# Hybrid layer: gated linear recurrence and gated depthwise convolution, prefill plus decode

A Trainium2 kernel in Tile, and a series of changes to it. Each change is traced through the code, then its result is given.

The kernel handles 1024 prompt tokens and 64 sample tokens as 1088 columns with channels on partitions. The fp32 operands of the input projection are split into a float32r high part and a low remainder, and three products per pair accumulate in PSUM banks, one bank per entry of `CHUNKS`. `project` streams split weights for one block of 128 output channels at a time; functions queued by `at` and convolution taps queued in `bg` are traced between its quarters, so vector, scalar and gpsimd work for earlier blocks runs beside the matmuls. The recurrence uses `tensor_tensor_scan`, the layer-norm statistics are gathered as running mean and squares over the eight channel blocks, and the gated results go through DRAM tiles `yd` to the output projection. Pools of tagged slots hold all tiles, and Tile orders every read and write and every reuse of a slot.

## The reference

~~~python
import jax, jax.numpy as jnp
from jax import lax
import numpy as np
D_MODEL = 2048
BATCH = 1
SEQ = 1024
DEPTH = 1
DEC_BATCH = 8
DEC_SEQ = 8
PAST_LEN = 8192
PAGE_SIZE = 128
D_MIX = D_MODEL
W_A = D_MIX // 2
W_B = D_MIX - W_A
N_HEADS_A = 8
HB_A = W_A // N_HEADS_A
N_GROUPS_B = 16
CONV_A = 4
CONV_B = 31
LRU_C = 8.0
D_IN = 2 * W_A + 3 * W_B
EPS = 1e-6
kernel_name = "hymba_style_rglru_conformer_conv_step"
def _rmsnorm(x, gain):
    x32 = x.astype(jnp.float32)
    return x32 * lax.rsqrt(jnp.mean(x32 * x32, axis=-1, keepdims=True) + EPS) * gain.astype(jnp.float32)
def _layernorm(x, gain, bias):
    mu = jnp.mean(x, axis=-1, keepdims=True)
    xc = x - mu
    var = jnp.mean(xc * xc, axis=-1, keepdims=True)
    return xc * lax.rsqrt(var + EPS) * gain.astype(jnp.float32) + bias.astype(jnp.float32)
def _dwconv_valid(x_pad, w, b):
    c = x_pad.shape[-1]
    out = lax.conv_general_dilated(
        x_pad, w.astype(jnp.float32)[:, None, :], window_strides=(1,), padding='VALID',
        dimension_numbers=('NWC', 'WIO', 'NWC'), feature_group_count=c)
    return out + b.astype(jnp.float32)
def _lru_combine(left, right):
    a1, b1 = left
    a2, b2 = right
    return a1 * a2, a2 * b1 + b2
def _layer(x, h0, buf_a, buf_b, norm_gain, w_in, conv_a_w, conv_a_b, gate_a_w, gate_a_b,
           gate_x_w, gate_x_b, lru_param, conv_b_w, conv_b_b, ln_b_gain, ln_b_bias, w_out):
    bsz, t = x.shape[0], x.shape[1]
    x32 = x.astype(jnp.float32)
    xn = _rmsnorm(x32, norm_gain)
    proj = jnp.einsum('btd,de->bte', xn, w_in.astype(jnp.float32))
    xa, ga, vb, gglu, gb = jnp.split(
        proj, [W_A, 2 * W_A, 2 * W_A + W_B, 2 * W_A + 2 * W_B], axis=-1)
    xa_pad = jnp.concatenate([buf_a.astype(jnp.float32), xa], axis=1)
    new_buf_a = xa_pad[:, -(CONV_A - 1):]
    xc = _dwconv_valid(xa_pad, conv_a_w, conv_a_b)
    xh = xc.reshape(bsz, t, N_HEADS_A, HB_A)
    r = jax.nn.sigmoid(jnp.einsum('bthi,hij->bthj', xh, gate_a_w.astype(jnp.float32))
                       .reshape(bsz, t, W_A) + gate_a_b.astype(jnp.float32))
    ig = jax.nn.sigmoid(jnp.einsum('bthi,hij->bthj', xh, gate_x_w.astype(jnp.float32))
                        .reshape(bsz, t, W_A) + gate_x_b.astype(jnp.float32))
    log_a = -LRU_C * r * jax.nn.softplus(-lru_param.astype(jnp.float32))
    a = jnp.exp(log_a)
    mult = jnp.sqrt(-jnp.expm1(2.0 * log_a))
    bterm = mult * (ig * xc)
    bterm = bterm.at[:, 0].add(a[:, 0] * h0.astype(jnp.float32))
    _, h = lax.associative_scan(_lru_combine, (a, bterm), axis=1)
    ya = h * jax.nn.silu(ga)
    u = vb * jax.nn.sigmoid(gglu)
    u_pad = jnp.concatenate([buf_b.astype(jnp.float32), u], axis=1)
    new_buf_b = u_pad[:, -(CONV_B - 1):]
    cb = _dwconv_valid(u_pad, conv_b_w, conv_b_b)
    cb = _layernorm(cb, ln_b_gain, ln_b_bias)
    yb = jax.nn.silu(cb) * jax.nn.silu(gb)
    y = jnp.einsum('bte,ed->btd', jnp.concatenate([ya, yb], axis=-1), w_out.astype(jnp.float32))
    return x32 + y, h[:, -1], new_buf_a, new_buf_b
def setup_inputs(seed: int = 0) -> dict:
    key = jax.random.key(seed)
    ks = jax.random.split(key, 24)
    f = jnp.float32
    nrm = lambda k, s, sc: jax.random.normal(k, s, f) * sc
    a_base = jax.random.uniform(ks[12], (DEPTH, W_A), f, 0.9, 0.999)
    return {
        "x_prompt": nrm(ks[0], (BATCH, SEQ, D_MODEL), 1.0),
        "x_sample": nrm(ks[1], (DEC_BATCH, DEC_SEQ, D_MODEL), 1.0),
        "state_lru_h": nrm(ks[2], (DEPTH, DEC_BATCH, W_A), 0.5),
        "state_lru_conv": nrm(ks[3], (DEPTH, DEC_BATCH, CONV_A - 1, W_A), 0.5),
        "state_glu_conv": nrm(ks[4], (DEPTH, DEC_BATCH, CONV_B - 1, W_B), 0.5),
        "norm_gain": 1.0 + nrm(ks[5], (DEPTH, D_MODEL), 0.02),
        "w_in": nrm(ks[6], (DEPTH, D_MODEL, D_IN), D_MODEL ** -0.5),
        "conv_a_w": nrm(ks[7], (DEPTH, CONV_A, W_A), CONV_A ** -0.5),
        "conv_a_b": nrm(ks[8], (DEPTH, W_A), 0.01),
        "gate_a_w": nrm(ks[9], (DEPTH, N_HEADS_A, HB_A, HB_A), HB_A ** -0.5),
        "gate_a_b": nrm(ks[10], (DEPTH, W_A), 0.01),
        "gate_x_w": nrm(ks[11], (DEPTH, N_HEADS_A, HB_A, HB_A), HB_A ** -0.5),
        "gate_x_b": nrm(ks[13], (DEPTH, W_A), 0.01),
        "lru_param": jnp.log(a_base) - jnp.log1p(-a_base),
        "conv_b_w": nrm(ks[14], (DEPTH, CONV_B, W_B), CONV_B ** -0.5),
        "conv_b_b": nrm(ks[15], (DEPTH, W_B), 0.01),
        "ln_b_gain": 1.0 + nrm(ks[16], (DEPTH, W_B), 0.02),
        "ln_b_bias": nrm(ks[17], (DEPTH, W_B), 0.01),
        "w_out": nrm(ks[18], (DEPTH, D_MIX, D_MODEL), D_MIX ** -0.5),
        "final_gain": 1.0 + nrm(ks[19], (D_MODEL,), 0.02),
    }
def reference(x_prompt, x_sample, state_lru_h, state_lru_conv, state_glu_conv,
              norm_gain, w_in, conv_a_w, conv_a_b, gate_a_w, gate_a_b, gate_x_w, gate_x_b,
              lru_param, conv_b_w, conv_b_b, ln_b_gain, ln_b_bias, w_out, final_gain):
    bp = x_prompt.shape[0]
    sdt = state_lru_h.dtype
    hp = x_prompt.astype(jnp.float32)
    hs = x_sample.astype(jnp.float32)
    ph, pca, pcb, sh, sca, scb = [], [], [], [], [], []
    for l in range(DEPTH):
        w = (norm_gain[l], w_in[l], conv_a_w[l], conv_a_b[l], gate_a_w[l], gate_a_b[l],
             gate_x_w[l], gate_x_b[l], lru_param[l], conv_b_w[l], conv_b_b[l],
             ln_b_gain[l], ln_b_bias[l], w_out[l])
        hp, h_p, ca_p, cb_p = _layer(
            hp, jnp.zeros((bp, W_A), jnp.float32), jnp.zeros((bp, CONV_A - 1, W_A), jnp.float32),
            jnp.zeros((bp, CONV_B - 1, W_B), jnp.float32), *w)
        hs, h_s, ca_s, cb_s = _layer(hs, state_lru_h[l], state_lru_conv[l], state_glu_conv[l], *w)
        ph.append(h_p); pca.append(ca_p); pcb.append(cb_p)
        sh.append(h_s); sca.append(ca_s); scb.append(cb_s)
    y_prompt = _rmsnorm(hp, final_gain).astype(x_prompt.dtype)
    y_sample = _rmsnorm(hs, final_gain).astype(x_sample.dtype)
    new_lru_h_prompt = jnp.stack(ph).astype(sdt)
    new_lru_conv_prompt = jnp.stack(pca).astype(sdt)
    new_glu_conv_prompt = jnp.stack(pcb).astype(sdt)
    new_lru_h_sample = jnp.stack(sh).astype(sdt)
    new_lru_conv_sample = jnp.stack(sca).astype(sdt)
    new_glu_conv_sample = jnp.stack(scb).astype(sdt)
    return (y_prompt, y_sample, new_lru_h_prompt, new_lru_conv_prompt, new_glu_conv_prompt,
            new_lru_h_sample, new_lru_conv_sample, new_glu_conv_sample)
_drawn_inputs = setup_inputs
def setup_inputs(seed=0):
    import zlib
    import numpy as np
    out = dict(_drawn_inputs(seed))
    spreads = {}
    factors = {'gate_a_b': 26.595,
     'gate_x_b': 8.0,
     'conv_b_b': 8.0,
     'ln_b_gain': 25.063,
     'ln_b_bias': 48.103,
     'final_gain': 8.463}
    for name, (base, spread) in spreads.items():
        noise = np.random.default_rng([zlib.crc32(name.encode()), seed]).standard_normal(out[name].shape)
        drawn = base * np.exp(spread * noise) if base else spread * noise
        out[name] = __import__('jax').numpy.asarray(drawn.astype(out[name].dtype))
    for name, factor in factors.items():
        out[name] = (out[name] * factor).astype(out[name].dtype)
    return out
~~~

## The kernel

This version passes the check below.

~~~python
from contextlib import ExitStack
import concourse.bass as bass
import concourse.tile as tile
from concourse import mybir
from concourse._compat import with_exitstack
F32 = mybir.dt.float32
F32R = mybir.dt.float32r
AF = mybir.ActivationFunctionType
ALU = mybir.AluOpType
PSUM = bass.MemoryType.PSUM
DRAM = bass.MemoryType.DRAM
P = 128
D = 2048
NK = D // P
W = 1024
NC = W // P
SEQ = 1024
DB = 8
DS = 8
NS = DB * DS
T = SEQ + NS
NT = SEQ // P + 1
CA = 4
CB = 31
G0 = 512
G1 = T - G0
LRU_C = 8.0
EPS = 1e-6
A_CONV = (0, 1, 3)
A_GATE = (2, 4, 6)
WARM = 8
URGENT = 200
LATER = 400
LN_AT = (0, 4, 6)
TAPS = {"xa": 3, "ga": 1, "gg": 2, "vb": 2}
C_BW = 0
C_BB = C_BW + CB
C_LG = C_BB + 1
C_LB = C_LG + 1
C_AW = C_LB + 1
C_AB = C_AW + CA
C_RB = C_AB + 1
C_XB = C_RB + 1
C_LP = C_XB + 1
NPAR = C_LP + 1
CHUNKS = ((0, 512, 0, 0), (512, 288, 1, 0), (800, 288, 1, 288))
ACH = ((0, 364), (364, 364), (728, 360))
US = (CB - 1) + SEQ
UW = CB - 1 + DS
AS = (CA - 1) + SEQ
AW = CA - 1 + DS
@with_exitstack
def hybrid_layer_kernel(
    ctx: ExitStack,
    tc: tile.TileContext,
    xT: bass.AP,
    x: bass.AP,
    w_in: bass.AP,
    w_out: bass.AP,
    gates: bass.AP,
    par: bass.AP,
    ngain: bass.AP,
    fgain: bass.AP,
    st_h: bass.AP,
    st_a: bass.AP,
    st_b: bass.AP,
    y: bass.AP,
    o_hp: bass.AP,
    o_ap: bass.AP,
    o_bp: bass.AP,
    o_hs: bass.AP,
    o_as: bass.AP,
    o_bs: bass.AP,
):
    nc = tc.nc
    V, S, G, PE = nc.vector, nc.scalar, nc.gpsimd, nc.tensor
    cp = ctx.enter_context(tc.tile_pool(name="cp", bufs=1))
    xp = ctx.enter_context(tc.tile_pool(name="xp", bufs=1))
    wp = ctx.enter_context(tc.tile_pool(name="wp", bufs=3))
    dp = ctx.enter_context(tc.tile_pool(name="dp", bufs=1, space=DRAM))
    ps = ctx.enter_context(tc.tile_pool(name="ps", bufs=8, space=PSUM))
    def bank(name):
        return ps.tile([P, 512], F32, tag="bank", name=name)
    ng = cp.tile([P, NK], F32, name="ng")
    eps = cp.tile([P, 1], F32, name="eps")
    prm = cp.tile([P, NC, NPAR], F32, name="prm")
    sta = cp.tile([P, NC, DB * (CA - 1)], F32, name="sta")
    sth = cp.tile([P, NC, DB], F32, name="sth")
    sp_p = cp.tile([P, NC], F32, name="sp_p")
    sp_n = cp.tile([P, NC], F32, name="sp_n")
    stat = tc.tile_pool(name="stat", bufs=1)
    sp = stat.__enter__()
    rstd = sp.tile([P, T], F32, name="rstd")
    ssx = sp.tile([P, 2 * NT], F32, name="ssx")
    ones = sp.tile([P, T], F32, tag="wmq", name="ones", bufs=2)[:, :P]
    nc.scalar.dma_start(ng, ngain)
    G.memset(eps, EPS)
    G.memset(ones, 1.0)
    warm = cp.tile([P, 1], F32, name="warm")
    S.copy(warm, eps)
    ones_r = cp.tile([P, P], F32R, name="ones_r")
    S.copy(ones_r, ones)
    wb = bank("warm")
    for _ in range(WARM):
        PE.matmul(wb[:, :P], ones, ones, start=True, stop=True)
    def refine(r, v, t):
        V.tensor_tensor(t, r, r, ALU.mult)
        V.tensor_tensor(t, t, v, ALU.mult)
        V.tensor_scalar(t, t, -0.5, 1.5, ALU.mult, ALU.add)
        V.tensor_tensor(r, r, t, ALU.mult)
    order = []
    for i in range(NC):
        order += [("gg", i, 24 + i), ("vb", i, 16 + i), ("xa", i, i), ("ga", i, 8 + i)]
    order += [("gb", i, 32 + i) for i in range(NC)]
    NQ = 4
    KQ = NK // NQ
    units = [[(n, 2 * u + kk) for n in (0, 1) for kk in (0, 1)] for u in range(NK // 2)]
    units += [[(n, q * KQ + kk) for kk in range(KQ)] for n in range(2, len(order)) for q in range(NQ)]
    wsplit = {}
    def split_unit(g, between=None):
        if g >= len(units):
            return
        raw = wp.tile([P, KQ * P], F32, tag="wr", name=f"wr{g}", bufs=2)
        run = []
        for m, (n, k) in enumerate(units[g]):
            if run and run[-1][0] == n:
                run[-1][3] = k + 1
            else:
                run.append([n, m, k, k + 1])
        hi = wp.tile([P, KQ * P], F32R, tag="wh", name=f"wh{g}")
        lo = wp.tile([P, KQ * P], F32R, tag="wl", name=f"wl{g}")
        wsplit[g] = (hi, lo)
        def split(sl):
            with tc.high_priority(URGENT):
                S.copy(hi[:, sl], raw[:, sl])
                V.tensor_sub(lo[:, sl], raw[:, sl], hi[:, sl].bitcast(F32))
        for n, m, k0, k1 in run:
            sl = slice(m * P, (m + k1 - k0) * P)
            nc.sync.dma_start(raw[:, sl], w_in[order[n][2], :, k0 * P : k1 * P])
            if between is not None:
                split(sl)
                between()
                between = None
            elif g == 0:
                split(sl)
        if g > 0:
            split(slice(0, KQ * P))
    xs_ = []
    head = tc.tile_pool(name="head", bufs=4, reuse_waits="tile")
    hp = head.__enter__()
    def load_x(k):
        raw = hp.tile([P, T], F32, tag="xraw", name=f"xraw{k}")
        if k == 0:
            split_unit(0, lambda: nc.sync.dma_start(raw[:, :G0], xT[k, :, :G0]))
            nc.sync.dma_start(raw[:, G0:], xT[k, :, G0:])
        else:
            nc.sync.dma_start(raw, xT[k])
        h0 = xp.tile([P, G0], F32R, tag=f"h{k}", name=f"xh{k}")
        l0 = xp.tile([P, G0], F32R, tag=f"l{k}", name=f"xl{k}")
        g1 = xp.tile([P, 2 * G1], F32R, tag=f"g{k}", name=f"xg{k}")
        h1, l1 = g1[:, :G1], g1[:, G1:]
        for o, n, hi, lo in ((0, G0, h0, l0), (G0, G1, h1, l1)):
            S.activation(hi, raw[:, o : o + n], AF.Copy, scale=ng[:, k : k + 1])
            V.scalar_tensor_tensor(
                lo, raw[:, o : o + n], ng[:, k : k + 1], hi.bitcast(F32), ALU.mult, ALU.subtract
            )
        xs_.append(((h0, h1), (l0, l1)))
    def project_unit(g, pts):
        hi, lo = wsplit.pop(g)
        for m, (n, k) in enumerate(units[g]):
            ks = slice(m * P, (m + 1) * P)
            first, last = k == 0, k == NK - 1
            xh, xl = xs_[k]
            for src, w_t, fl, ll in ((xh, hi, first, False), (xl, hi, False, False), (xh, lo, False, last)):
                for c, (t0, tn, gr, go) in enumerate(CHUNKS):
                    PE.matmul(
                        pts[n][c][:, :tn], w_t[:, ks], src[gr][:, go : go + tn], start=fl, stop=ll
                    )
    yd = [dp.tile([P, T], F32, name=f"yd{k}") for k in range(NK)]
    cbd = [dp.tile([P, T], F32, name=f"cbd{i}") for i in range(NC)]
    rd = dp.tile([1, T], F32, name="rd")
    AHEAD = 2
    bg = []
    def pump(cnt):
        for _ in range(min(cnt, len(bg))):
            with tc.high_priority(-LATER):
                bg.pop(0)()
    pts0 = {n: [bank(f"pp{n}_{c}") for c in range(3)] for n in (0, 1)}
    load_x(0)
    load_x(1)
    split_unit(1)
    NH = NK // 2
    for u in range(NH):
        if u < NH - 1:
            load_x(2 * u + 2)
            load_x(2 * u + 3)
        else:
            nc.sync.dma_start(prm, par)
            nc.sync.dma_start(sta, st_a)
            nc.sync.dma_start(sth, st_h)
        split_unit(u + AHEAD)
        project_unit(u, pts0)
    def project(n, after):
        pts = {n: [bank(f"pp{n}_{c}") for c in range(3)]}
        for q in range(NQ):
            g = NH + (n - 2) * NQ + q
            split_unit(g + AHEAD)
            project_unit(g, pts)
            for f in hooks.pop((n, q), ()):
                f()
            pump(after)
        return pts[n]
    def softplus_consts():
        lp = prm[:, :, C_LP]
        e = cp.tile([P, NC], F32, name="sp_e")
        s = cp.tile([P, NC], F32, name="sp_s")
        s2 = cp.tile([P, NC], F32, name="sp_s2")
        V.tensor_scalar(e, lp, -1.0, None, ALU.mult)
        V.tensor_scalar(sp_n, e, 0.0, None, ALU.max)
        V.tensor_tensor(s, lp, e, ALU.min)
        S.activation(e, s, AF.Exp)
        V.tensor_scalar(s2, e, 2.0, None, ALU.add)
        V.reciprocal(s2, s2)
        V.tensor_tensor(s, e, s2, ALU.mult)
        V.tensor_tensor(s2, s, s, ALU.mult)
        V.tensor_scalar(e, s2, 1.0 / 17.0, 1.0 / 15.0, ALU.mult, ALU.add)
        for m in (13, 11, 9, 7, 5, 3):
            V.tensor_tensor(e, e, s2, ALU.mult)
            V.tensor_scalar(e, e, 1.0 / m, None, ALU.add)
        V.tensor_tensor(e, e, s2, ALU.mult)
        V.tensor_scalar(e, e, 1.0, None, ALU.add)
        V.tensor_tensor(e, e, s, ALU.mult)
        V.scalar_tensor_tensor(sp_p, e, 2.0, sp_n, ALU.mult, ALU.add)
        V.tensor_scalar(sp_n, sp_p, -LRU_C, None, ALU.mult)
        V.tensor_scalar(sp_p, sp_p, LRU_C, None, ALU.mult)
    hooks = {}
    def at(n, q, f):
        hooks.setdefault((n + q // NQ, q % NQ), []).append(f)
    def partition_sum(pt, src, c, name):
        t0, tn = ACH[c]
        hi, lo = tt(f"{name}h{c}", F32R), tt(f"{name}l{c}", F32R)
        S.copy(hi[:, :tn], src)
        V.tensor_sub(lo[:, :tn], src, hi[:, :tn].bitcast(F32))
        PE.matmul(pt[:, :tn], ones_r, hi[:, :tn], start=True, stop=False)
        PE.matmul(pt[:, :tn], ones_r, lo[:, :tn], start=False, stop=True)
    def square_x(n):
        t0, h = n // 2 * P, n % 2
        m = min(P, T - t0)
        if n % 4 < 2:
            xt = sp.tile([P, T], F32, tag="wmq", name=f"xt{n}", bufs=2)
        else:
            xt = full(*((("cb", f"xt{n}", 1), ("sg", f"xt{n}", 2))[n % 4 - 2]))
        if n < 2:
            G.tensor_copy(xt[:, :1], xs_[NK - 2 + n][0][0][:, :1].bitcast(F32))
        G.dma_start(xt[:m, : D // 2], x[t0 : t0 + m, h * (D // 2) : (h + 1) * (D // 2)])
        c = h * NT + n // 2
        S.activation(xt[:m, : D // 2], xt[:m, : D // 2], AF.Square, accum_out=ssx[:m, c : c + 1])
    def rms_stats():
        v, r, t = (sp.tile([P, NT], F32, name=f"rms{m}") for m in range(3))
        V.tensor_tensor(v, ssx[:, :NT], ssx[:, NT:], ALU.add)
        V.tensor_scalar(v, v, 1.0 / D, EPS, ALU.mult, ALU.add)
        S.activation(r, v, AF.Sqrt)
        V.reciprocal(r, r)
        refine(r, v, t)
        G.dma_start(rd[0, :SEQ].rearrange("(n p) -> p n", p=P), r[:, : NT - 1])
        G.dma_start(rd[0, SEQ:].rearrange("(n p) -> p n", p=NS), r[:NS, NT - 1 :])
        G.dma_start(rstd, rd.partition_broadcast(P))
    def full(tag, name, bufs):
        return ka.tile([P, T], F32, tag=tag, name=name, bufs=bufs)
    def tt(name, dt=F32):
        return kb.tile([P, 364], dt, tag="t", name=name, bufs=9)
    def col(c, i):
        return prm[:, i, c : c + 1]
    def scaled(sg, pts):
        for c, (t0, tn, _, _) in enumerate(CHUNKS):
            V.tensor_tensor(sg[:, t0 : t0 + tn], pts[c][:, :tn], rstd[:, t0 : t0 + tn], ALU.mult)
    def spans(dst, off, s0, sw):
        for c, (t0, tn, _, _) in enumerate(CHUNKS):
            pn = min(tn, SEQ - t0)
            yield c, slice(0, pn), slice(t0, t0 + pn), dst[:, off + t0 : off + t0 + pn], None
            if pn < tn:
                d = dst[:, s0 : s0 + DB * sw].rearrange("p (b s) -> p b s", s=sw)[:, :, off:]
                yield c, slice(pn, tn), slice(SEQ, T), d, DS
    def fold(ap, s):
        return ap if s is None else ap.rearrange("p (b s) -> p b s", s=s)
    def b_gate(sg):
        S.activation(sg, sg, AF.Sigmoid)
        V.tensor_tensor(sg, sg, rstd, ALU.mult)
    def u_buffer(i):
        u = kb.tile([P, US + DB * UW], F32, tag="u", name=f"u{i}")
        us = u[:, US:].rearrange("p (b s) -> p b s", s=UW)
        sb = kb.tile([P, DB * (CB - 1)], F32, tag="stb", name=f"stb{i}")
        nc.sync.dma_start(sb, st_b[i])
        G.memset(u[:, : CB - 1], 0.0)
        G.tensor_copy(us[:, :, : CB - 1], sb.rearrange("p (b s) -> p b s", s=CB - 1))
        return u, us
    def b_conv(i, u, us):
        G.dma_start(o_bp[i], u[:, SEQ : SEQ + CB - 1])
        G.dma_start(o_bs[i].rearrange("p (b s) -> p b s", s=CB - 1), us[:, :, DS:])
        cb = full("cb", f"cb{i}", 1)
        cs = cb[:, SEQ:].rearrange("p (b s) -> p b s", s=DS)
        def tap(j):
            w = col(C_BW + j, i)
            if j == 0:
                V.tensor_scalar(cb[:, :SEQ], u[:, :SEQ], w, col(C_BB, i), ALU.mult, ALU.add)
                V.tensor_scalar(cs, us[:, :, :DS], w, col(C_BB, i), ALU.mult, ALU.add)
            else:
                V.scalar_tensor_tensor(cb[:, :SEQ], u[:, j : j + SEQ], w, cb[:, :SEQ], ALU.mult, ALU.add)
                V.scalar_tensor_tensor(cs, us[:, :, j : j + DS], w, cs, ALU.mult, ALU.add)
        def stats():
            G.dma_start(cbd[i], cb)
            wm, wq = wmq
            if i == 0:
                S.copy(wm, cb)
                G.memset(wq, 0.0)
                return
            d = full("sg", f"wd{i}", 2)
            V.tensor_sub(d, cb, wm)
            V.scalar_tensor_tensor(wm, d, 1.0 / (i + 1), wm, ALU.mult, ALU.add)
            S.activation(d, d, AF.Square, scale=float((i / (i + 1.0)) ** 0.5))
            V.tensor_add(wq, wq, d)
        for j in range(CB):
            bg.append(lambda j=j: tap(j))
        bg.append(stats)
    def a_half(n, i, pts):
        xa = kb.tile([P, AS + DB * AW], F32, tag="xa", name=f"xa{i}")
        xs = xa[:, AS:].rearrange("p (b s) -> p b s", s=AW)
        G.memset(xa[:, : CA - 1], 0.0)
        G.tensor_copy(xs[:, :, : CA - 1], sta[:, i].rearrange("p (b s) -> p b s", s=CA - 1))
        for c, cs, tk, d, s in spans(xa, CA - 1, AS, AW):
            V.tensor_tensor(d, fold(pts[c][:, cs], s), fold(rstd[:, tk], s), ALU.mult)
        G.dma_start(o_ap[i], xa[:, SEQ : SEQ + CA - 1])
        G.dma_start(o_as[i].rearrange("p (b s) -> p b s", s=CA - 1), xs[:, :, DS:])
        gw = kb.tile([P, 2 * P], F32, tag="gw", name=f"gw{i}")
        nc.sync.dma_start(gw, gates[i])
        gh = kb.tile([P, 2 * P], F32R, tag="gh", name=f"gh{i}")
        gl = kb.tile([P, 2 * P], F32R, tag="gl", name=f"gl{i}")
        S.copy(gh, gw)
        V.tensor_sub(gl, gw, gh.bitcast(F32))
        out = []
        hs_ = []
        def conv(c):
            t0, tn = ACH[c]
            xc = tt(f"xc{i}_{c}")
            pn = min(tn, SEQ - t0)
            parts = [(xc[:, :pn], lambda j: xa[:, t0 + j : t0 + j + pn])]
            if pn < tn:
                parts.append((fold(xc[:, pn:tn], DS), lambda j: xs[:, :, j : j + DS]))
            for o, src in parts:
                V.tensor_scalar(o, src(0), col(C_AW, i), col(C_AB, i), ALU.mult, ALU.add)
                for j in range(1, CA):
                    V.scalar_tensor_tensor(o, src(j), col(C_AW + j, i), o, ALU.mult, ALU.add)
            ch = tt(f"ch{i}_{c}", F32R)
            cl = tt(f"cl{i}_{c}", F32R)
            S.copy(ch[:, :tn], xc[:, :tn])
            V.tensor_sub(cl[:, :tn], xc[:, :tn], ch[:, :tn].bitcast(F32))
            out.append((xc, ch, cl))
        for c in range(len(ACH)):
            at(n + 1, A_CONV[c], lambda c=c: conv(c))
            at(n + 1, A_GATE[c], lambda c=c: a_chunk(i, out[c], gh, gl, c, hs_))
    def a_chunk(i, xcs, gh, gl, c, hs_):
        t0, tn = ACH[c]
        xc, ch, cl = xcs
        pn = min(tn, SEQ - t0)
        pr, px = bank(f"pr{i}_{c}"), bank(f"px{i}_{c}")
        for pt, o in ((pr, 0), (px, P)):
            PE.matmul(pt[:, :tn], gh[:, o : o + P], ch[:, :tn], start=True, stop=False)
            PE.matmul(pt[:, :tn], gh[:, o : o + P], cl[:, :tn], start=False, stop=False)
            PE.matmul(pt[:, :tn], gl[:, o : o + P], ch[:, :tn], start=False, stop=True)
        r, ig, a, q, h = (tt(f"{nm}{i}_{c}") for nm in ("r", "ig", "a", "q", "h"))
        S.activation(r[:, :tn], pr[:, :tn], AF.Sigmoid, bias=col(C_RB, i))
        S.activation(ig[:, :tn], px[:, :tn], AF.Sigmoid, bias=col(C_XB, i))
        S.activation(a[:, :tn], r[:, :tn], AF.Exp, scale=sp_n[:, i : i + 1])
        S.activation(r[:, :tn], r[:, :tn], AF.Tanh, scale=sp_p[:, i : i + 1])
        S.activation(q[:, :tn], a[:, :tn], AF.Square)
        V.scalar_tensor_tensor(q[:, :tn], q[:, :tn], 1.0, r[:, :tn], ALU.add, ALU.mult)
        S.activation(q[:, :tn], q[:, :tn], AF.Sqrt)
        V.tensor_tensor(ig[:, :tn], ig[:, :tn], xc[:, :tn], ALU.mult)
        V.tensor_tensor(ig[:, :tn], ig[:, :tn], q[:, :tn], ALU.mult)
        if pn < tn:
            a0 = fold(a[:, pn:tn], DS)[:, :, 0]
            b0 = fold(ig[:, pn:tn], DS)[:, :, 0]
            ah = kb.tile([P, DB], F32, tag="ah", name=f"ah{i}")
            V.tensor_tensor(ah, a0, sth[:, i], ALU.mult)
            V.tensor_tensor(b0, b0, ah, ALU.add)
            V.memset(a0, 0.0)
        V.tensor_tensor_scan(
            h[:, :tn], a[:, :tn], ig[:, :tn], 0.0 if c == 0 else hs_[-1], ALU.mult, ALU.add
        )
        hs_.append(h[:, tn - 1 : tn])
        if pn < tn:
            G.dma_start(o_hp[i], h[:, pn - 1 : pn])
            hs = kb.tile([P, DB], F32, tag="hs", name=f"hs{i}")
            G.tensor_copy(hs, fold(h[:, pn:tn], DS)[:, :, DS - 1])
            G.dma_start(o_hs[i], hs)
        hb[i, c] = h
        if (i, c) in ready:
            ready.pop((i, c))()
    hb = {}
    ready = {}
    def a_out(n, i, pts):
        sg = full("sg", f"sga{i}", 2)
        scaled(sg, pts)
        S.activation(sg, sg, AF.Silu)
        def gated(c):
            t0, tn = ACH[c]
            V.tensor_tensor(sg[:, t0 : t0 + tn], hb.pop((i, c))[:, :tn], sg[:, t0 : t0 + tn], ALU.mult)
            if c == len(ACH) - 1:
                G.dma_start(yd[i], sg)
        for c in range(len(ACH)):
            if (i, c) in hb:
                gated(c)
            else:
                ready[i, c] = lambda c=c: gated(c)
    head.__exit__(None, None, None)
    wka = tc.tile_pool(name="wka", bufs=1, reuse_waits="tile")
    ka = wka.__enter__()
    wkb = tc.tile_pool(name="wkb", bufs=1, reuse_waits="tile")
    kb = wkb.__enter__()
    sg = full("sg", "sg0", 2)
    u, us = u_buffer(0)
    with tc.high_priority(LATER):
        for c, (t0, tn, _, _) in enumerate(CHUNKS):
            S.copy(sg[:, t0 : t0 + tn], pts0[0][c][:, :tn])
        for c, cs, tk, d, s in spans(u, CB - 1, US, UW):
            S.copy(d, fold(pts0[1][c][:, cs], s))
    def first_b():
        V.tensor_tensor(sg, sg, rstd, ALU.mult)
        b_gate(sg)
        for c, cs, tk, d, s in spans(u, CB - 1, US, UW):
            V.tensor_tensor(d, d, fold(sg[:, tk], s), ALU.mult)
        b_conv(0, u, us)
    G.memset(ssx, 1.0)
    for n in range(2 * NT):
        at(2, n // 4, lambda n=n: square_x(n))
    at(2, 4, rms_stats)
    wmq = []
    at(2, 4, lambda: wmq.extend(sp.tile([P, T], F32, tag="wmq", name=f"wmq{m}", bufs=2) for m in range(2)))
    at(2, 2, softplus_consts)
    at(2, 5, first_b)
    conv = None
    for n, (kind, i, ct) in enumerate(order):
        if kind == "gb":
            break
        if n < 2:
            continue
        pts = project(n, TAPS[kind] if i < NC - 1 else 4)
        if kind == "gg":
            sg = full("sg", f"sg{i}", 2)
            scaled(sg, pts)
            b_gate(sg)
        elif kind == "vb":
            pump(len(bg))
            u, us = u_buffer(i)
            for c, cs, tk, d, s in spans(u, CB - 1, US, UW):
                V.tensor_tensor(d, fold(pts[c][:, cs], s), fold(sg[:, tk], s), ALU.mult)
            b_conv(i, u, us)
        elif n == 2:
            at(n, 6, lambda n=n, i=i, pts=pts: a_half(n + 1, i, pts))
        elif kind == "xa":
            a_half(n, i, pts)
        else:
            a_out(n, i, pts)
    wm, wq = wmq
    def ln_mean():
        for c, (t0, tn) in enumerate(ACH):
            sl = slice(t0, t0 + tn)
            pt = bank(f"lm{c}")
            partition_sum(pt, wm[:, sl], c, "lm")
            d = tt(f"ld{c}")
            V.tensor_scalar(pt[:, :tn], pt[:, :tn], 1.0 / P, None, ALU.mult)
            V.tensor_tensor(d[:, :tn], wm[:, sl], pt[:, :tn], ALU.subtract)
            V.tensor_copy(wm[:, sl], pt[:, :tn])
            S.activation(d[:, :tn], d[:, :tn], AF.Square, scale=float(NC) ** 0.5)
            V.tensor_tensor(wq[:, sl], d[:, :tn], wq[:, sl], ALU.add)
    def ln_rstd():
        for c, (t0, tn) in enumerate(ACH):
            sl = slice(t0, t0 + tn)
            pv = bank(f"lv{c}")
            partition_sum(pv, wq[:, sl], c, "lv")
            v, t = tt(f"lw{c}"), tt(f"lt{c}")
            V.tensor_scalar(v[:, :tn], pv[:, :tn], 1.0 / W, EPS, ALU.mult, ALU.add)
            S.activation(wq[:, sl], v[:, :tn], AF.Sqrt)
            V.reciprocal(wq[:, sl], wq[:, sl])
            refine(wq[:, sl], v[:, :tn], t[:, :tn])
    def finish_b(i, sg):
        cb = full("cb", f"cr{i}", 1) if i % 2 else kb.tile([P, T], F32, tag="u", name=f"cr{i}")
        nc.sync.dma_start(cb, cbd[i])
        V.tensor_sub(cb, cb, wm)
        V.tensor_tensor(cb, cb, wq, ALU.mult)
        S.activation(cb, cb, AF.Silu, scale=col(C_LG, i), bias=col(C_LB, i))
        V.tensor_tensor(sg, sg, cb, ALU.mult)
        G.dma_start(yd[NC + i], sg)
    for n in range(4 * NC, 5 * NC):
        i = n - 4 * NC
        if i == 1:
            at(n, LN_AT[0], lambda: pump(len(bg)))
            at(n, LN_AT[0], ln_mean)
            at(n, LN_AT[1], ln_rstd)
            at(n, LN_AT[2], lambda sg=sg0: finish_b(0, sg))
        if i > 1:
            at(n, LN_AT[2] - NQ, lambda i=i, sg=sg: finish_b(i - 1, sg))
        pts = project(n, 8)
        sg = full("sg", f"sgb{i}", 2)
        if i == 0:
            sg0 = sg
        scaled(sg, pts)
        S.activation(sg, sg, AF.Silu)
    finish_b(NC - 1, sg)
    wkb.__exit__(None, None, None)
    wka.__exit__(None, None, None)
    stat.__exit__(None, None, None)
    oa = ctx.enter_context(tc.tile_pool(name="oa", bufs=1, reuse_waits="tile"))
    ob = ctx.enter_context(tc.tile_pool(name="ob", bufs=1, reuse_waits="tile"))
    NB = D // 512
    groups = [[(t, P) for t in range(0, G0, P)], [(t, P) for t in range(G0, SEQ, P)] + [(SEQ, NS)]]
    ys = [[None] * NK, [None] * NK]
    def load_y(g, k):
        o, n = ((0, G0), (G0, G1))[g]
        raw = ob.tile([P, G1], F32, tag="yr", name=f"yr{g}_{k}", bufs=3)
        nc.sync.dma_start(raw[:, :n], yd[k][:, o : o + n])
        if g == 0:
            hi = xp.tile([P, G0], F32R, tag=f"h{k}", name=f"yh{k}")
            lo = xp.tile([P, G0], F32R, tag=f"l{k}", name=f"yl{k}")
            S.copy(hi, raw[:, :n])
            V.tensor_sub(lo, raw[:, :n], hi.bitcast(F32))
            ys[0][k] = {t: (hi[:, t : t + P], lo[:, t : t + P]) for t, _ in groups[0]}
            return
        yt = xp.tile([P, 2 * G1], F32R, tag=f"g{k}", name=f"yg{k}")
        for c0, m, h0, l0 in ((0, G0, 0, G0), (G0, NS, 2 * G0, 2 * G0 + NS)):
            hi, lo = yt[:, h0 : h0 + m], yt[:, l0 : l0 + m]
            S.copy(hi, raw[:, c0 : c0 + m])
            V.tensor_sub(lo, raw[:, c0 : c0 + m], hi.bitcast(F32))
        ys[1][k] = {
            t: (yt[:, t - G0 : t - G0 + P], yt[:, t : t + P]) for t, _ in groups[1][:-1]
        }
        ys[1][k][SEQ] = (yt[:, 2 * G0 :], None)
    steps = [(g, j, k) for g in range(2) for j in range(NB) for k in range(NK)]
    last0 = len(steps) - NK
    osplit = {}
    xtags = [f"{a}{k}" for a in "hl" for k in range(NK)]
    nz = (len(groups[1]) - 1) * NB
    spare = []
    fg = {}
    def raw_slot(s, g, j, k):
        if g == 0:
            tg = f"g{k}" if j < NB - 1 or k < NK // 2 else f"h{k - NK // 2}"
            return xp.tile([P, 512], F32, tag=tg, name=f"or{s}")
        if j < NB - 2:
            return xp.tile([P, 512], F32, tag=f"l{k}", name=f"or{s}")
        if s >= last0 and s % 2:
            return ob.tile([P, 512], F32, tag="yr", name=f"or{s}", bufs=3)
        return wp.tile([P, 512], F32, tag="wr", name=f"or{s}", bufs=2)
    def split_out(s):
        if s >= len(steps) or s in osplit:
            return
        g, j, k = steps[s]
        raw = raw_slot(s, g, j, k)
        nc.sync.dma_start(raw, w_out[k * P : (k + 1) * P, j * 512 : (j + 1) * 512])
        if s == last0:
            spare.extend(xp.tile([P, 512], F32R, tag=tg, name=f"w{tg}") for tg in xtags[nz:])
            for n in range(len(groups[0]) - 1):
                big = oa.tile([P, D], F32R, tag=f"z{n}", name=f"wz{n}")
                spare.extend(big[:, m * 512 : (m + 1) * 512] for m in range(NB))
        if s >= last0 and spare:
            hi, lo = spare.pop(0), spare.pop(0)
        else:
            hi = wp.tile([P, 512], F32R, tag="wh", name=f"oh{s}")
            lo = wp.tile([P, 512], F32R, tag="wl", name=f"ol{s}")
        with tc.high_priority(URGENT):
            S.copy(hi, raw)
            V.tensor_sub(lo, raw, hi.bitcast(F32))
        osplit[s] = (hi, lo)
    zt = {}
    ssq = {}
    def multiply(s, t, pt, cols=slice(0, 512)):
        g, j, k = steps[s]
        hi, lo = (w[:, cols] for w in osplit[s])
        yh, yl = ys[g][k][t]
        PE.matmul(pt, yh, hi, start=k == 0, stop=False)
        PE.matmul(pt, yh, lo, start=False, stop=k == NK - 1 and yl is None)
        if yl is not None:
            PE.matmul(pt, yl, hi, start=False, stop=k == NK - 1)
    def z_block(g, n, j):
        t, tn = groups[g][n]
        if g == 0 or tn < P:
            if j == 0:
                tg = n if g == 0 else len(groups[0]) - 1
                zt[t] = oa.tile([P, D], F32, tag=f"z{tg}", name=f"z{t}")
            return zt[t][:tn, j * 512 : (j + 1) * 512]
        if j == 0:
            zt[t] = []
        zt[t].append(xp.tile([P, 512], F32, tag=xtags[n * NB + j], name=f"z{t}_{j}"))
        return zt[t][j]
    def residual(g, j, n, pt, z, c0=0, cn=512, m=None):
        t, tn = groups[g][n]
        m = j if m is None else m
        js = slice(j * 512 + c0, j * 512 + c0 + cn)
        xr = ob.tile([P, 512], F32, tag="xr", name=f"xr{t}_{j}_{c0}", bufs=2)
        xr = xr[:tn, :cn]
        z = z[:, c0 : c0 + cn]
        nc.sync.dma_start(xr, x[t : t + tn, js])
        if m == 0:
            ssq[t] = ob.tile([P, NB + 1], F32, tag="ssq", name=f"ssq{t}", bufs=6)
        if tn < P:
            S.copy(z, pt[tn : 2 * tn])
            V.tensor_tensor(xr, xr, z, ALU.add)
        V.tensor_tensor(z, pt[:tn], xr, ALU.add)
        S.activation(xr, z, AF.Square, accum_out=ssq[t][:tn, m : m + 1])
        if js.stop < D:
            V.tensor_tensor(z, z, fg[0][:tn, js], ALU.mult)
            return None
        return lambda: V.tensor_tensor(z, z, fg[0][:tn, js], ALU.mult)
    def finish(g, n, parts, queue, last):
        t, tn = groups[g][n]
        v, r, w = (ob.tile([P, 1], F32, tag=f"r{m}", name=f"r{m}_{t}", bufs=2) for m in range(3))
        v, r, w = v[:tn], r[:tn], w[:tn]
        V.tensor_reduce(v, ssq[t][:tn, : parts - 1], mybir.AxisListType.X, ALU.add)
        V.tensor_scalar(v, v, 1.0 / D, EPS, ALU.mult, ALU.add)
        V.scalar_tensor_tensor(v, ssq[t][:tn, parts - 1 : parts], 1.0 / D, v, ALU.mult, ALU.add)
        S.activation(r, v, AF.Sqrt)
        last()
        V.reciprocal(r, r)
        V.scalar_tensor_tensor(w, r, r, v, ALU.mult, ALU.mult)
        V.tensor_scalar(w, w, -0.5, 1.5, ALU.mult, ALU.add)
        V.tensor_tensor(w, w, r, ALU.mult)
        z = zt.pop(t)
        if isinstance(z, list):
            for j in range(NB):
                if j % 2:
                    S.activation(z[j], z[j], AF.Copy, scale=w)
                else:
                    V.tensor_scalar(z[j], z[j], w, None, ALU.mult)
                queue.dma_start(y[t : t + tn, j * 512 : (j + 1) * 512], z[j])
            return
        h = D * 3 // 8
        S.activation(z[:tn, :h], z[:tn, :h], AF.Copy, scale=w)
        V.tensor_scalar(z[:tn, h:], z[:tn, h:], w, None, ALU.mult)
        queue.dma_start(y[t : t + tn, h:], z[:tn, h:])
        queue.dma_start(y[t : t + tn, :h], z[:tn, :h])
    for s in range(AHEAD):
        split_out(s)
    for s, (g, j, k) in enumerate(steps[:last0]):
        if k == 0:
            pts = [bank(f"po{g}_{j}_{n}") for n in range(len(groups[g]))]
        split_out(s + AHEAD)
        if g == 0 and j == 0:
            load_y(0, k)
        if g == 0 and j == NB - 1:
            load_y(1, (k + NK // 2) % NK)
        if s == NK // 2:
            fg[0] = ob.tile([P, D], F32, name="fg")
            nc.sync.dma_start(fg[0], fgain.partition_broadcast(P))
        if g == 1 and j == NB - 2:
            split_out(last0 + k)
        for n, (t, tn) in enumerate(groups[g]):
            multiply(s, t, pts[n])
        osplit.pop(s)
        if k == NK - 1:
            for n in range(len(groups[g])):
                last = residual(g, j, n, pts[n], z_block(g, n, j))
                if g == 0 and j == NB - 1:
                    finish(g, n, NB, G, last)
    for n, (t, tn) in enumerate(groups[1]):
        z = z_block(1, n, NB - 1)
        widths = ((0, 512),) if tn == P else ((0, 256), (256, 256))
        for m, (c0, cn) in enumerate(widths):
            pt = bank(f"pz{n}_{m}")
            for k in range(NK):
                multiply(last0 + k, t, pt[:, :cn], slice(c0, c0 + cn))
            last = residual(1, NB - 1, n, pt[:, :cn], z, c0, cn, NB - 1 + m)
        finish(1, n, NB - 1 + len(widths), nc.sync, last)
def kernel(**inputs):
    import numpy as _np
    import concourse.bacc as _bacc
    import concourse.tile as _tile
    from concourse import mybir as _mybir
    from concourse.bass_utils import run_bass_kernel_spmd as _run
    inp = {k: _np.asarray(v) for k, v in inputs.items()}
    def cm(a):
        a = a.reshape(-1, NC, P)
        return a.transpose(1, 2, 0)
    xall = _np.concatenate([inp["x_prompt"].reshape(SEQ, D), inp["x_sample"].reshape(NS, D)], 0)
    par = _np.concatenate(
        [
            cm(inp[k][0])
            for k in (
                "conv_b_w", "conv_b_b", "ln_b_gain", "ln_b_bias", "conv_a_w", "conv_a_b",
                "gate_a_b", "gate_x_b", "lru_param",
            )
        ],
        2,
    )
    arrs = {
        "xT": xall.T.reshape(NK, P, T),
        "x": xall,
        "w_in": inp["w_in"][0].reshape(NK, P, 5 * NC, P).transpose(2, 1, 0, 3).reshape(5 * NC, P, D),
        "w_out": inp["w_out"][0],
        "gates": _np.concatenate([inp["gate_a_w"][0], inp["gate_x_w"][0]], 2),
        "par": par.transpose(1, 0, 2),
        "ngain": inp["norm_gain"][0].reshape(NK, P).T,
        "fgain": inp["final_gain"],
        "st_h": cm(inp["state_lru_h"][0]).transpose(1, 0, 2),
        "st_a": cm(inp["state_lru_conv"][0]).transpose(1, 0, 2),
        "st_b": cm(inp["state_glu_conv"][0]),
    }
    outs = [
        ("y", (T, D)),
        ("o_hp", (NC, P, 1)),
        ("o_ap", (NC, P, CA - 1)),
        ("o_bp", (NC, P, CB - 1)),
        ("o_hs", (NC, P, DB)),
        ("o_as", (NC, P, DB * (CA - 1))),
        ("o_bs", (NC, P, DB * (CB - 1))),
    ]
    nc = _bacc.Bacc("TRN2", target_bir_lowering=False, num_devices=1)
    feed, args = {}, []
    for name, a in arrs.items():
        a = _np.ascontiguousarray(a)
        feed[f"in_{name}_dram"] = a
        args.append(
            nc.dram_tensor(f"in_{name}_dram", a.shape, _mybir.dt.from_np(a.dtype), kind="ExternalInput").ap()
        )
    for name, shape in outs:
        args.append(nc.dram_tensor(f"out_{name}_dram", shape, F32, kind="ExternalOutput").ap())
    with _tile.TileContext(nc) as tc:
        hybrid_layer_kernel(tc, *args)
    r = _run(nc, [feed], core_ids=[0])
    o = {name: _np.asarray(r.results[0][f"out_{name}_dram"]) for name, _ in outs}
    def tm(a, rows):
        return _np.ascontiguousarray(a.transpose(2, 0, 1)).reshape((1,) + rows + (W,))
    return (
        o["y"][:SEQ].reshape(1, SEQ, D),
        o["y"][SEQ:].reshape(DB, DS, D),
        tm(o["o_hp"], (1,)),
        tm(o["o_ap"], (1, CA - 1)),
        tm(o["o_bp"], (1, CB - 1)),
        tm(o["o_hs"], (DB,)),
        tm(o["o_as"], (DB, CA - 1)),
        tm(o["o_bs"], (DB, CB - 1)),
    )
~~~

## The check

Each version is built for the chip and then run in the instruction-level simulator with its race detector on. The run must end, and the outputs must be finite and agree with the reference within bounds. A version can fail by a data race (a PSUM bank conflict among them), a semaphore race, a deadlock, NaN or inf, wrong values, a read of memory that it has not written, or a refusal by the build. The simulator fills memory that was never written with NaN and refuses most reads of bytes that still belong to an earlier tile. Tile gives a tile its slot at its first write; tiles of one tag take their slots in the order in which the code first writes them, while other ready work may be reordered; a deadlock over slots is found when the kernel is built.

## Change 1, to the kernel above

~~~diff
--- before.py
+++ after.py
@@ -43,7 +43,7 @@
 C_XB = C_RB + 1
 C_LP = C_XB + 1
 NPAR = C_LP + 1
-CHUNKS = ((0, 512, 0, 0), (512, 288, 1, 0), (800, 288, 1, 288))
+CHUNKS = ((0, 512, 0, 0), (512, 320, 1, 0), (832, 256, 1, 320))
 ACH = ((0, 364), (364, 364), (728, 360))
 US = (CB - 1) + SEQ
 UW = CB - 1 + DS
@@ -146,6 +146,7 @@
         if g > 0:
             split(slice(0, KQ * P))
     xs_ = []
+    xg_ = []
     head = tc.tile_pool(name="head", bufs=4, reuse_waits="tile")
     hp = head.__enter__()
     def load_x(k):
~~~

The change moves the boundary between the second and third entries of `CHUNKS` from column 800 to 832 and adds an empty list `xg_`. Two things are to be checked: whether the `go` offsets select, from the second-group tiles of `xs_`, the columns that each chunk's `t0` names, and whether `spans` still separates prompt columns from sample columns at `SEQ` inside the last chunk.

`load_x` fills `h1` and `l1` from columns 512 to 1087 of `raw`, so element j of either tile is column 512 + j. The second chunk, `(512, 320, 1, 0)`, takes elements 0 to 319, columns 512 to 831. The third, `(832, 256, 1, 320)`, takes elements 320 to 575, columns 832 to 1087, and 320 + 256 equals `G1` = 576. The three chunks cover all 1088 columns once, and 320 fp32 values fill 1280 of a bank's 2048 bytes.

`spans` computes `pn = min(tn, SEQ - t0)`. For the second chunk this is min(320, 512) = 320, all prompt. For the third it is min(256, 192) = 192: bank columns 0 to 191 are tokens 832 to 1023, and `slice(pn, tn)` leaves 64 columns, exactly `slice(SEQ, T)`, which `fold` shapes as 8 by 8.

`scaled` and the `pts0` copies index with the same `t0` and `tn`, and the empty `xg_` feeds no instruction. Every projected column keeps its place.

Verdict: it passes the check.

Result: the version passed the check.

## Change 2, on top of change 1

~~~diff
--- before.py
+++ after.py
@@ -166,6 +166,7 @@
                 lo, raw[:, o : o + n], ng[:, k : k + 1], hi.bitcast(F32), ALU.mult, ALU.subtract
             )
         xs_.append(((h0, h1), (l0, l1)))
+        xg_.append(g1)
     def project_unit(g, pts):
         hi, lo = wsplit.pop(g)
         for m, (n, k) in enumerate(units[g]):
@@ -173,10 +174,22 @@
             first, last = k == 0, k == NK - 1
             xh, xl = xs_[k]
             for src, w_t, fl, ll in ((xh, hi, first, False), (xl, hi, False, False), (xh, lo, False, last)):
-                for c, (t0, tn, gr, go) in enumerate(CHUNKS):
+                for c, (t0, tn, gr, go) in enumerate(CHUNKS[:2]):
                     PE.matmul(
                         pts[n][c][:, :tn], w_t[:, ks], src[gr][:, go : go + tn], start=fl, stop=ll
                     )
+            t0, tn, gr, go = CHUNKS[2]
+            both = xg_[k].rearrange("p (s t) -> p s t", s=2)[:, :, go : go + tn]
+            pt = pts[n][2]
+            PE.matmul(
+                pt[:, : 2 * tn].rearrange("p (s t) -> p s t", s=2), hi[:, ks], both, start=first, stop=False
+            )
+            PE.matmul(pt[:, :tn], lo[:, ks], xh[gr][:, go : go + tn], start=False, stop=last)
+    def join(pts):
+        tn = CHUNKS[2][1]
+        low = kb.tile([P, tn], F32, tag="stb", name="low")
+        S.copy(low, pts[2][:, tn : 2 * tn])
+        V.tensor_tensor(pts[2][:, :tn], pts[2][:, :tn], low, ALU.add)
     yd = [dp.tile([P, T], F32, name=f"yd{k}") for k in range(NK)]
     cbd = [dp.tile([P, T], F32, name=f"cbd{i}") for i in range(NC)]
     rd = dp.tile([1, T], F32, name="rd")
@@ -210,6 +223,7 @@
             for f in hooks.pop((n, q), ()):
                 f()
             pump(after)
+        join(pts[n])
         return pts[n]
     def softplus_consts():
         lp = prm[:, :, C_LP]
@@ -421,6 +435,8 @@
     sg = full("sg", "sg0", 2)
     u, us = u_buffer(0)
     with tc.high_priority(LATER):
+        join(pts0[0])
+        join(pts0[1])
         for c, (t0, tn, _, _) in enumerate(CHUNKS):
             S.copy(sg[:, t0 : t0 + tn], pts0[0][c][:, :tn])
         for c, cs, tk, d, s in spans(u, CB - 1, US, UW):
~~~

The change computes the last chunk's `xh` and `xl` products with `hi` in one matmul over both halves of a bank, and `join` adds the halves. Two things are to be checked: whether both halves of `pts[n][2]` accumulate correctly under the single `start=first`, and whether `low` and the `stb{i}` tiles can take turns in the `stb` slot without a deadlock.

`g1` holds `h1` in its first 576 columns and `l1` in the next 576, so `both` takes elements 320 to 575 of each, tokens 832 to 1087. Its matmul writes `pt[:, :512]`, a whole bank. At k = 0 `start=first` clears the bank's bits and overwrites both halves; the `lo` matmul follows with `start=False` and adds on columns 0 to 255, whose bits are set. The Trainium skill, page "PSUM — Partial Sum Buffer", states this rule and that `last_mm` has no effect. The left half ends as hi·xh + lo·xh, the right as hi·xl, and `join` adds them with one PSUM input.

The `stb` tag has one slot, now 1024 bytes. Its first writes run `stb0`, `low`, `low`, then one `low` per `project` and one `stb{i}` after each later `vb` projection. `stb{i}` is read by `G.tensor_copy` inside `u_buffer`; `low` is read on the next line of `join`. Each reader stands ahead of the next tile's first write and depends only on earlier lines, so the slot is always handed on.

Verdict: it passes the check.

Result: the version passed the check.

## Change 3, on top of change 2

~~~diff
--- before.py
+++ after.py
@@ -169,30 +169,32 @@
         xg_.append(g1)
     def project_unit(g, pts):
         hi, lo = wsplit.pop(g)
+        wide, part, rest = [], [], []
         for m, (n, k) in enumerate(units[g]):
             ks = slice(m * P, (m + 1) * P)
             first, last = k == 0, k == NK - 1
             xh, xl = xs_[k]
             for src, w_t, fl, ll in ((xh, hi, first, False), (xl, hi, False, False), (xh, lo, False, last)):
                 for c, (t0, tn, gr, go) in enumerate(CHUNKS[:2]):
-                    PE.matmul(
-                        pts[n][c][:, :tn], w_t[:, ks], src[gr][:, go : go + tn], start=fl, stop=ll
-                    )
+                    to = wide if c == 0 else part
+                    to.append((w_t is lo, pts[n][c][:, :tn], w_t[:, ks], src[gr][:, go : go + tn], fl, ll))
             t0, tn, gr, go = CHUNKS[2]
             both = xg_[k].rearrange("p (s t) -> p s t", s=2)[:, :, go : go + tn]
             pt = pts[n][2]
-            PE.matmul(
-                pt[:, : 2 * tn].rearrange("p (s t) -> p s t", s=2), hi[:, ks], both, start=first, stop=False
+            wide.append(
+                (False, pt[:, : 2 * tn].rearrange("p (s t) -> p s t", s=2), hi[:, ks], both, first, False)
             )
-            PE.matmul(pt[:, :tn], lo[:, ks], xh[gr][:, go : go + tn], start=False, stop=last)
+            rest.append((True, pt[:, :tn], lo[:, ks], xh[gr][:, go : go + tn], False, last))
+        for group in (wide, part, rest):
+            for _, out, w, mv, fl, ll in sorted(group, key=lambda z: z[0]):
+                PE.matmul(out, w, mv, start=fl, stop=ll)
     def join(pts):
         tn = CHUNKS[2][1]
-        low = kb.tile([P, tn], F32, tag="stb", name="low")
+        low = sp.tile([P, tn], F32, name="low", tag="low")
         S.copy(low, pts[2][:, tn : 2 * tn])
         V.tensor_tensor(pts[2][:, :tn], pts[2][:, :tn], low, ALU.add)
     yd = [dp.tile([P, T], F32, name=f"yd{k}") for k in range(NK)]
     cbd = [dp.tile([P, T], F32, name=f"cbd{i}") for i in range(NC)]
-    rd = dp.tile([1, T], F32, name="rd")
     AHEAD = 2
     bg = []
     def pump(cnt):
@@ -249,6 +251,12 @@
         V.tensor_scalar(sp_n, sp_p, -LRU_C, None, ALU.mult)
         V.tensor_scalar(sp_p, sp_p, LRU_C, None, ALU.mult)
     hooks = {}
+    squares = []
+    def add_squares():
+        for m, d in squares:
+            S.activation(d, d, AF.Square, scale=float((m / (m + 1.0)) ** 0.5))
+            V.tensor_add(wmq[1], wmq[1], d)
+        squares.clear()
     def at(n, q, f):
         hooks.setdefault((n + q // NQ, q % NQ), []).append(f)
     def partition_sum(pt, src, c, name):
@@ -277,9 +285,28 @@
         S.activation(r, v, AF.Sqrt)
         V.reciprocal(r, r)
         refine(r, v, t)
-        G.dma_start(rd[0, :SEQ].rearrange("(n p) -> p n", p=P), r[:, : NT - 1])
-        G.dma_start(rd[0, SEQ:].rearrange("(n p) -> p n", p=NS), r[:NS, NT - 1 :])
-        G.dma_start(rstd, rd.partition_broadcast(P))
+        for n in range(0, NT, 2):
+            t0 = n * P
+            tn = min(2 * P, T - t0)
+            c, o = divmod(t0, 512)
+            nb = -(-tn // P)
+            w = min(tn, P)
+            dg, hi, lo = tt(f"dg{n}"), tt(f"dh{n}", F32R), tt(f"dl{n}", F32R)
+            G.affine_select(
+                out=dg[:, :tn].rearrange("p (b t) -> p b t", t=w),
+                in_=r[:, n : n + nb].unsqueeze(2).to_broadcast([P, nb, w]),
+                pattern=[[0, nb], [1, w]],
+                base=0,
+                channel_multiplier=-1,
+                compare_op=ALU.is_equal,
+                fill=0.0,
+            )
+            S.copy(hi[:, :tn], dg[:, :tn])
+            V.tensor_sub(lo[:, :tn], dg[:, :tn], hi[:, :tn].bitcast(F32))
+            pt = bank(f"rb{n}")
+            PE.matmul(pt[:, :tn], ones_r, hi[:, :tn], start=True, stop=False)
+            PE.matmul(pt[:, :tn], ones_r, lo[:, :tn], start=False, stop=True)
+            S.copy(rstd[:, t0 : t0 + tn], pt[:, :tn])
     def full(tag, name, bufs):
         return ka.tile([P, T], F32, tag=tag, name=name, bufs=bufs)
     def tt(name, dt=F32):
@@ -304,10 +331,8 @@
     def u_buffer(i):
         u = kb.tile([P, US + DB * UW], F32, tag="u", name=f"u{i}")
         us = u[:, US:].rearrange("p (b s) -> p b s", s=UW)
-        sb = kb.tile([P, DB * (CB - 1)], F32, tag="stb", name=f"stb{i}")
-        nc.sync.dma_start(sb, st_b[i])
         G.memset(u[:, : CB - 1], 0.0)
-        G.tensor_copy(us[:, :, : CB - 1], sb.rearrange("p (b s) -> p b s", s=CB - 1))
+        G.dma_start(us[:, :, : CB - 1], st_b[i].rearrange("p (b s) -> p b s", s=CB - 1))
         return u, us
     def b_conv(i, u, us):
         G.dma_start(o_bp[i], u[:, SEQ : SEQ + CB - 1])
@@ -332,11 +357,12 @@
             d = full("sg", f"wd{i}", 2)
             V.tensor_sub(d, cb, wm)
             V.scalar_tensor_tensor(wm, d, 1.0 / (i + 1), wm, ALU.mult, ALU.add)
-            S.activation(d, d, AF.Square, scale=float((i / (i + 1.0)) ** 0.5))
-            V.tensor_add(wq, wq, d)
+            squares.append((i, d))
         for j in range(CB):
             bg.append(lambda j=j: tap(j))
         bg.append(stats)
+        if i > 0:
+            at(4 * i + 1, 5, add_squares)
     def a_half(n, i, pts):
         xa = kb.tile([P, AS + DB * AW], F32, tag="xa", name=f"xa{i}")
         xs = xa[:, AS:].rearrange("p (b s) -> p b s", s=AW)
@@ -454,7 +480,7 @@
     wmq = []
     at(2, 4, lambda: wmq.extend(sp.tile([P, T], F32, tag="wmq", name=f"wmq{m}", bufs=2) for m in range(2)))
     at(2, 2, softplus_consts)
-    at(2, 5, first_b)
+    at(2, 6, first_b)
     conv = None
     for n, (kind, i, ct) in enumerate(order):
         if kind == "gb":
@@ -473,7 +499,7 @@
                 V.tensor_tensor(d, fold(pts[c][:, cs], s), fold(sg[:, tk], s), ALU.mult)
             b_conv(i, u, us)
         elif n == 2:
-            at(n, 6, lambda n=n, i=i, pts=pts: a_half(n + 1, i, pts))
+            at(n, 5, lambda n=n, i=i, pts=pts: a_half(n + 1, i, pts))
         elif kind == "xa":
             a_half(n, i, pts)
         else:
@@ -512,6 +538,7 @@
         i = n - 4 * NC
         if i == 1:
             at(n, LN_AT[0], lambda: pump(len(bg)))
+            at(n, LN_AT[0], add_squares)
             at(n, LN_AT[0], ln_mean)
             at(n, LN_AT[1], ln_rstd)
             at(n, LN_AT[2], lambda sg=sg0: finish_b(0, sg))
~~~

The change reorders the projection matmuls, broadcasts `rstd` through matmuls, moves `low` to `sp`, loads `st_b` directly into `us` and postpones squaring to `add_squares`. Two things are to be checked: whether the two `sg` slots suffice while `squares` holds each `d`, and whether the `wide`, `part`, `rest` order keeps each bank's `start` matmul ahead of its other matmuls.

`sg` has two slots. `stats` is the last of 32 entries in `bg`, and `TAPS` over four quarters gives 12 + 4 + 8 + 8, so `wd1` to `wd5` are first written in the last quarter of `project(4i+5)`. `sga{i}` had its last chunk at hook (4i+4, 2), so only `sg{i+1}` lives beside `wd{i}`. `add_squares` reads `wd{i}` at hook (4i+6, 1), ahead of `sga{i+1}`. `wd6`, written at (28, 3), is read at (30, 1) beside `sg7`. `wd7` is read at (33, 0), after `sga7` ends at (32, 2) and ahead of `sgb1`.

Chunk 0 lies in `wide` and chunk 1 in `part`, sorted stably with `hi` first, so the `start` entry of k = 0 leads each bank and the `lo` entry of k = 15 ends it. Chunk 2 starts in `wide`; its `lo` entries are in `rest`. The Trainium skill, page "TensorE: Matmul & The Clock Gate", states that matmuls start and complete in program order.

`sp` gains 1024 bytes for `low`, and `kb` loses its 1024-byte `stb` slot.

Verdict: it passes the check.

Result: the version passed the check.

## Change 4, on top of change 2

~~~diff
--- before.py
+++ after.py
@@ -169,30 +169,32 @@
         xg_.append(g1)
     def project_unit(g, pts):
         hi, lo = wsplit.pop(g)
+        wide, part, rest = [], [], []
         for m, (n, k) in enumerate(units[g]):
             ks = slice(m * P, (m + 1) * P)
             first, last = k == 0, k == NK - 1
             xh, xl = xs_[k]
             for src, w_t, fl, ll in ((xh, hi, first, False), (xl, hi, False, False), (xh, lo, False, last)):
                 for c, (t0, tn, gr, go) in enumerate(CHUNKS[:2]):
-                    PE.matmul(
-                        pts[n][c][:, :tn], w_t[:, ks], src[gr][:, go : go + tn], start=fl, stop=ll
-                    )
+                    to = wide if c == 0 else part
+                    to.append((w_t is lo, pts[n][c][:, :tn], w_t[:, ks], src[gr][:, go : go + tn], fl, ll))
             t0, tn, gr, go = CHUNKS[2]
             both = xg_[k].rearrange("p (s t) -> p s t", s=2)[:, :, go : go + tn]
             pt = pts[n][2]
-            PE.matmul(
-                pt[:, : 2 * tn].rearrange("p (s t) -> p s t", s=2), hi[:, ks], both, start=first, stop=False
+            wide.append(
+                (False, pt[:, : 2 * tn].rearrange("p (s t) -> p s t", s=2), hi[:, ks], both, first, False)
             )
-            PE.matmul(pt[:, :tn], lo[:, ks], xh[gr][:, go : go + tn], start=False, stop=last)
+            rest.append((True, pt[:, :tn], lo[:, ks], xh[gr][:, go : go + tn], False, last))
+        for group in (wide, part, rest):
+            for _, out, w, mv, fl, ll in sorted(group, key=lambda z: z[0]):
+                PE.matmul(out, w, mv, start=fl, stop=ll)
     def join(pts):
         tn = CHUNKS[2][1]
-        low = kb.tile([P, tn], F32, tag="stb", name="low")
+        low = sp.tile([P, tn], F32, name="low", tag="low")
         S.copy(low, pts[2][:, tn : 2 * tn])
         V.tensor_tensor(pts[2][:, :tn], pts[2][:, :tn], low, ALU.add)
     yd = [dp.tile([P, T], F32, name=f"yd{k}") for k in range(NK)]
     cbd = [dp.tile([P, T], F32, name=f"cbd{i}") for i in range(NC)]
-    rd = dp.tile([1, T], F32, name="rd")
     AHEAD = 2
     bg = []
     def pump(cnt):
@@ -249,6 +251,12 @@
         V.tensor_scalar(sp_n, sp_p, -LRU_C, None, ALU.mult)
         V.tensor_scalar(sp_p, sp_p, LRU_C, None, ALU.mult)
     hooks = {}
+    squares = []
+    def add_squares():
+        for m, d in squares:
+            S.activation(d, d, AF.Square, scale=float((m / (m + 1.0)) ** 0.5))
+            V.tensor_add(wmq[1], wmq[1], d)
+        squares.clear()
     def at(n, q, f):
         hooks.setdefault((n + q // NQ, q % NQ), []).append(f)
     def partition_sum(pt, src, c, name):
@@ -277,9 +285,28 @@
         S.activation(r, v, AF.Sqrt)
         V.reciprocal(r, r)
         refine(r, v, t)
-        G.dma_start(rd[0, :SEQ].rearrange("(n p) -> p n", p=P), r[:, : NT - 1])
-        G.dma_start(rd[0, SEQ:].rearrange("(n p) -> p n", p=NS), r[:NS, NT - 1 :])
-        G.dma_start(rstd, rd.partition_broadcast(P))
+        for n in range(0, NT, 2):
+            t0 = n * P
+            tn = min(2 * P, T - t0)
+            c, o = divmod(t0, 512)
+            nb = -(-tn // P)
+            w = min(tn, P)
+            dg, hi, lo = tt(f"dg{n}"), tt(f"dh{n}", F32R), tt(f"dl{n}", F32R)
+            G.affine_select(
+                out=dg[:, :tn].rearrange("p (b t) -> p b t", t=w),
+                in_=r[:, n : n + nb].unsqueeze(2).to_broadcast([P, nb, w]),
+                pattern=[[0, nb], [1, w]],
+                base=0,
+                channel_multiplier=-1,
+                compare_op=ALU.is_equal,
+                fill=0.0,
+            )
+            S.copy(hi[:, :tn], dg[:, :tn])
+            V.tensor_sub(lo[:, :tn], dg[:, :tn], hi[:, :tn].bitcast(F32))
+            pt = bank(f"rb{n}")
+            PE.matmul(pt[:, :tn], ones_r, hi[:, :tn], start=True, stop=False)
+            PE.matmul(pt[:, :tn], ones_r, lo[:, :tn], start=False, stop=True)
+            S.copy(rstd[:, t0 : t0 + tn], pt[:, :tn])
     def full(tag, name, bufs):
         return ka.tile([P, T], F32, tag=tag, name=name, bufs=bufs)
     def tt(name, dt=F32):
@@ -337,6 +364,8 @@
         for j in range(CB):
             bg.append(lambda j=j: tap(j))
         bg.append(stats)
+        if i > 0:
+            at(4 * i + 1, 5, add_squares)
     def a_half(n, i, pts):
         xa = kb.tile([P, AS + DB * AW], F32, tag="xa", name=f"xa{i}")
         xs = xa[:, AS:].rearrange("p (b s) -> p b s", s=AW)
@@ -454,7 +483,7 @@
     wmq = []
     at(2, 4, lambda: wmq.extend(sp.tile([P, T], F32, tag="wmq", name=f"wmq{m}", bufs=2) for m in range(2)))
     at(2, 2, softplus_consts)
-    at(2, 5, first_b)
+    at(2, 6, first_b)
     conv = None
     for n, (kind, i, ct) in enumerate(order):
         if kind == "gb":
@@ -473,7 +502,7 @@
                 V.tensor_tensor(d, fold(pts[c][:, cs], s), fold(sg[:, tk], s), ALU.mult)
             b_conv(i, u, us)
         elif n == 2:
-            at(n, 6, lambda n=n, i=i, pts=pts: a_half(n + 1, i, pts))
+            at(n, 5, lambda n=n, i=i, pts=pts: a_half(n + 1, i, pts))
         elif kind == "xa":
             a_half(n, i, pts)
         else:
@@ -512,6 +541,7 @@
         i = n - 4 * NC
         if i == 1:
             at(n, LN_AT[0], lambda: pump(len(bg)))
+            at(n, LN_AT[0], add_squares)
             at(n, LN_AT[0], ln_mean)
             at(n, LN_AT[1], ln_rstd)
             at(n, LN_AT[2], lambda sg=sg0: finish_b(0, sg))
~~~

The change reorders the projection matmuls, broadcasts `rstd` through matmuls, moves `low` to `sp` with `stb` kept in `kb`, and adds hooks for `add_squares`. Two things are to be checked: whether the two `sg` slots suffice for each `d` that `stats` makes, and whether `low` and `stb` both fit in SBUF beside the other tiles of the open pools.

`stats` allocates `d` in tag `sg`, squares it with `S.activation(d, d, AF.Square, ...)` and ends with `V.tensor_add(wq, wq, d)`. So `d` has its last reader inside `stats`, `squares` stays empty, and `add_squares` emits nothing. With at most one other `sg` tile alive there, two slots suffice.

SBUF is counted per partition with tiles rounded up to 32 bytes. `cp` takes 3168, `xp` 16 × (2048 + 2048 + 4608) = 139264, and `wp` 8 × 2048 = 16384. `sp` takes 4352 for `rstd`, 8704 for `wmq`, 288 for `ssx` and the `rms` tiles, and now 1024 for `low`: 14368. `ka` takes 3 × 4352 = 13056. The sum is 186240.

The Trainium skill, page "SBUF — State Buffer", gives about 208 KiB usable, 212992 bytes, which leaves at most 26752 for `wkb`. Its tags need 9 × 1472 for `t`, 5440 for `u`, 4480 for `xa`, 3072 for `gw`, `gh` and `gl`, 960 for `stb` and 64 for `ah` and `hs`: 27264. That is at least 512 bytes too many, so `wkb` cannot be placed.

Verdict: the build refuses it.

Result: the version was refused by the build.

~~~text
ValueError: Not enough space for pool "wkb" with 26.625 kb per partition, max_allocated=0 in MemoryType.SB. There was 25.96875 kb per partition left
  Pool allocated at kernel.py:463
  line 774, in kernel: hybrid_layer_kernel(tc, *args)
~~~
